# A change to a kernel

A Trainium2 kernel in raw Bass. Each change is traced through the code before it is run; then its result is given, and at the end why.

## The inputs

From the reference program:

~~~python
D_MODEL = 1024
BATCH = 1
SEQ = 512
DEPTH = 1
MEM_LEN = 256
HD = 64
SB_HEADS = 8
FOX_HEADS = 8
MEM_HEADS = 4
MEM_HD = 128
D_SB = SB_HEADS * HD
D_FOX = FOX_HEADS * HD
D_MEM = MEM_HEADS * MEM_HD
N_BRANCH = 3
D_FF = 4 * D_MODEL
BLOCK_Q = 128
EPS = 1e-6
NEG_INF = -1e30
SPLITS = (D_SB, D_SB, D_SB, D_FOX, D_FOX, D_FOX, FOX_HEADS, D_MEM, N_BRANCH * D_MODEL)
D_IN = sum(SPLITS)
CHUNK = 64
A_HEADS = 8
A_DK = 128
A_DV = 128
A_QK = A_HEADS * A_DK
A_VW = A_HEADS * A_DV
CONV_K = 4
A_CONV_CH = 2 * A_QK + A_VW
B_HEADS = 16
B_DH = 64
B_W = B_HEADS * B_DH
BAND_CHUNKS = 8
BAND_LEN = (BAND_CHUNKS + 1) * CHUNK
MAX_REL = 256
N_REL = (CHUNK - 1) + MAX_REL + 1
M_HEADS = 4
M_DH = D_MODEL // M_HEADS
D_FF_2 = ((8 * D_MODEL + 3 * 256 - 1) // (3 * 256)) * 256
IN_SPLITS = (A_QK, A_QK, A_VW, A_VW, A_HEADS, A_HEADS, B_W, B_W, B_W, D_MODEL, D_MODEL)
N_IN = sum(IN_SPLITS)
_drawn_inputs = setup_inputs
def setup_inputs(seed=0):
    out = dict(first_inputs(seed))
    for name, value in second_inputs(seed + 1).items():
        if name != "x":
            out[name + "_2"] = value
    return out
def setup_inputs(seed=0):
    import zlib
    import numpy as np
    out = dict(_drawn_inputs(seed))
    spreads = {}
    factors = {'g_mix_norm': 5.003,
     'g_mem_norm': 8.0,
     'g_fox_q': 8.0,
     'g_fox_k': 8.0,
     'g_mem_q': 8.0,
     'g_mem_k': 8.0,
     'g_mlp_norm': 3.028,
     'norm_mix_2': 7.69,
     'head_norm_2': 8.0,
     'rel_bias_2': 3.099,
     'norm_xattn_2': 8.0,
     'norm_mem_2': 8.0,
     'norm_ffn_2': 19.347,
     'norm_final_2': 8.059}
    for name, (base, spread) in spreads.items():
        noise = np.random.default_rng([zlib.crc32(name.encode()), seed]).standard_normal(out[name].shape)
        drawn = base * np.exp(spread * noise) if base else spread * noise
        out[name] = __import__('jax').numpy.asarray(drawn.astype(out[name].dtype))
    for name, factor in factors.items():
        out[name] = (out[name] * factor).astype(out[name].dtype)
    return out
~~~

## The kernel

This version passes the check below. Parts that the changes do not touch are left out, as marked.

~~~python
from collections import Counter
from contextlib import ExitStack
from dataclasses import dataclass, field
import concourse.bass as bass
from concourse import mybir
F32 = mybir.dt.float32
F32R = mybir.dt.float32r
I32 = mybir.dt.int32
BF16 = mybir.dt.bfloat16
ACT = mybir.ActivationFunctionType
ALU = mybir.AluOpType
AX = mybir.AxisListType
T = 512
# ... lines 14 to 18 left out
UNIT = 8
NEG = -1e30
VECS = [("g_mix_norm", 8), ("g_mem_norm", 8), ("g_mlp_norm", 8), ("norm_mix_2", 8), ("norm_xattn_2", 8),
        ("norm_mem_2", 8), ("norm_ffn_2", 8), ("norm_final_2", 8), ("g_fox_q", 1), ("g_fox_k", 1),
        ("g_mem_q", 1), ("g_mem_k", 1), ("head_norm_2", 1), ("conv_w_2", 96),
        ("b_forget", 8), ("a_log_2", 8), ("dt_bias_2", 8)]
VOFF = {}
for _n, _w in VECS:
# ... lines 27 to 36 stand in the diff
    r, c = i[:, None], i[None, :]
    cf = np.zeros((128, NCF), np.float32)
    def put(name, a):
        cf[:, CF[name][0]:CF[name][0] + CF[name][1]] = a
    put("ident", r == c)
    put("ones", 1.0)
    put("nones", -1.0)
    put("pair", r // 64 == c // 64)
    put("ntri", np.where(r >= c, -1.0, 0.0))
    put("tri", r <= np.arange(896)[None, :] - 384)
    put("ctri", (r <= c) & (r // 64 == c // 64))
    put("cend", r // 64 == c // 64)
    lev = []
# ... lines 50 to 63 stand in the diff
    place: str
    freed: list
    bank: int = -1
    before: list = field(default_factory=list)
@dataclass(eq=False)
class Gemm:
    name: str
    col: int
# ... lines 72 to 89 left out
class Hand:
    def __init__(self, k, engine):
        self.k, self.engine, self.tail, self.waited = k, engine, None, {}
    def up(self, name, *keys, by=1):
        sem = SEM.get(name, name)
        n = self.k.count[sem] = self.k.count[sem] + by
        for key in keys:
            self.k.values[name, key] = n
        self.tail = name, n
        return self.k.sem(sem), by
# ... lines 100 to 105 left out
class Kernel:
    def __init__(self, nc, ctx, dram, values, tails):
        self.nc, self.ctx, self.dram, self.values, self.tails = nc, ctx, dram, values, tails
        self.count, self.sems, self.open = Counter(), {}, []
        self.first = not values
# ... lines 111 to 119 left out
    def at(self, name, key):
        return self.sem(name), 1 if self.first else self.values[name, key]
# ... lines 122 to 125 left out
    def cf(self, name, a=0, n=None):
        o, w = CF[name]
        return self.cft[:, o + a:o + a + (n or w)]
    def cb(self, name):
        o, w = CB[name]
        return self.cbt[:, o:o + w]
    def sb(self, name, shape, dt=F32):
        cm = self.nc.sbuf_tensor(name, shape, dt)
        self.open.append(cm)
        return cm.__enter__()
# ... lines 136 to 138 left out
    def allocate(self):
        sb, two = self.sb, range(2)
# ... lines 141 to 168 left out
    def allocate_block1(self):
        sb, two = self.sb, range(2)
# ... lines 171 to 196 left out
    def allocate_block2(self):
        sb, two = self.sb, range(2)
        self.ya = sb("ya", [128, 8, T])
        m1 = len(self.open)
        self.oa = sb("oah", [128, 8, T], F32R), sb("oal", [128, 8, T], F32R)
        self.cx = [sb(f"cx{i}", [128, T + 3]) for i in two]
# ... lines 203 to 218 stand in the diff
        self.bq, self.bk = [sb(f"bq{i}", [128, T]) for i in two], [sb(f"bk{i}", [128, T]) for i in two]
        self.bv, self.bvT = [sb(f"bv{i}", [128, 4, 128]) for i in two], sb("bvT", [128, T])
        self.band = [sb(f"band{i}", [128, T]) for i in range(4)]
        self.bd = {n: [sb(f"bd{n}{i}", [128, w]) for i in two] for n, w in (("p", T), ("pt", T), ("st", 4), ("zb", T))}
# ... lines 223 to 225 left out
    def allocate_xattn(self):
        sb, two = self.sb, range(2)
# ... lines 228 to 235 left out
def st(kind, what, *uses):
    return kind, what, uses
# ... lines 238 to 248 left out
def pipe(items):
    tail = None
    for g, n in items:
        yield from mix(*([g] if tail is None else [g, tail]))
        tail = n
# ... lines 254 to 295 left out
class Schedule:
# ... lines 297 to 299 left out
    def gemm(self, name, col, ks, src, ev, place, freed, n=T, extra=(), **a):
# ... lines 301 to 304 left out
    def proj(self, name, col, out, place, ph, scale=1.0):
        key = (name, col, 0)
# ... lines 307 to 341 left out
        for _ in range(3):
# ... lines 343 to 349 left out
        src = ("mem", w)
# ... lines 351 to 366 left out
    def residual(self, name, src, ks, ph=None, gain=None, free=None):
# ... lines 368 to 399 left out
        r, key = k.qr[s][:], ("w_in", col, 0)
# ... lines 401 to 467 left out
    def block1(self):
# ... lines 469 to 487 left out
        gcol = (3592, 4616, 5640)
# ... lines 489 to 510 left out
    def ff1(self):
        k = self.k
        yield [st("tables", None)]
        for c in range(4):
            for m in range(8):
                name, col, t = "w_ff_up", 1024 * c + 128 * m, 8 * c + m
# ... lines 517 to 522 left out
    def gdn_scalars(self):
# ... lines 524 to 529 left out
        ub, ub2 = Use("b7", [("gs_row", 0)]), Use("b6", [("gs_row", 1)])
        rows = [Use(f"gbc{h}", self.gbc_freed(h)) for h in range(2)]
# ... lines 532 to 579 left out
    def gdn_prep(self, h):
        u = {}
        U = lambda n, place, *freed: u.setdefault(n, Use(place, list(freed)))
# ... lines 583 to 585 left out
        side = [[st("gp_eg", (h, u), U("eg", "gRk", ("gp_egc", h), ("gp_qd", h))), self.decay(h, "incl", ("gp_pt", h))],
                [st("gp_qd", (h, u), U("egc", f"ceg{c}", *self.scan_freed(h)), U("qd", f"cqd{c}", *self.scan_freed(h)),
                    U("qk", "b2", ("gp_pt", h)), U("pt", f"cpt{c}", *self.scan_freed(h)))],
                [st("gp_rk", (h, u), U("ktr", "b2", ("gp_kd", h)), U("Rk", "gRk", ("pe_wt", h)), U("kd", f"ckd{c}", *self.scan_freed(h)))],
                [st("gp_rv", (h, u), U("vtr", "b2", ("gp_rv", h)), U("Rv", "gRv", ("pe_u", h)))]]
        if h < 6:
            r = Use(f"gbc{h % 2}", self.gbc_freed(h + 2))
            side[0].append(st("gdn_rows", (h + 2, r), r))
        yield [st("gp_kk", (h, u), u["kk"], u["LT"])]
        yield [st("gp_xy", (h, u), u["ltr"], u["X"], u["Y"])] + side[0]
        for n in range(1, 6):
            yield [st("gp_P", (h, n, u), U(("P", n), "b3", ("gp_P", (h, n))), U(("p1", n), "gP", ("pe_Y", (h, n))))] + (side[n] if n < 4 else [])
# ... lines 598 to 604 stand in the diff
        return st("decay", (h, mask, u), u)
    def scan_freed(self, h):
        return [("pe_po", (h, 7)), ("gc_u", (h, 7)), ("gc_s", (h, 6))]
    def gdn_scan(self, h):
        k, c = self.k, h % 2
        u = {"b6": Use("b6", [("gc_o", h)]), "S": Use(f"cs{c}", [("pe_po", (h, 7))]), "oT": Use("goT", [("sp_hi", ("oa", h)), ("sp_lo", ("oa", h))])}
        for _ in range(3):
# ... lines 612 to 626 left out
    def block2(self):
        k = self.k
        yield [st("lo_engine", "pool"), st("gdn_start", None)]
        yield from self.proj("w_in_2", 4096, k.goT, Use("goT", [("pe_small", "gdn")]), "mix2")
        yield from par(self.gdn_scalars(), self.gdn_proj(0))
        pre = {}
        def pre_gates(i):
            bufs = [(f"g{n}{i}", k.g3[i][n]) for n in "qkv"] + ([("gz2", k.gz[2]), ("gz0", k.gz[0])] if i else [])
# ... lines 635 to 641 stand in the diff
            if h >= 1:
                g.append(self.gdn_scan(h - 1))
            if h < 8:
                g.append(self.gdn_prep(h))
# ... lines 646 to 731 left out
        for kind, what, uses in steps:
# ... lines 733 to 772 left out
def tensor_program(k, pe):
    hand = Hand(k, "pe")
    at, up, fresh = k.at, hand.up, hand.fresh
    bank = [b[:] for b in k.banks]
    blk = [slice(128 * j, 128 * j + 128) for j in range(4)]
    def mm(out, w, r, start, stop):
        return pe.matmul(out, w, r, start=start, stop=stop, skip_group_check=True)
    def tr(out, in_):
        return pe.transpose(out, in_, k.cf("ident"))
    def free(use):
        for ref in use.before:
            if fresh(*ref):
                pe.wait_ge(*at(*ref))
# ... lines 786 to 795 left out
        if g.src in ("osb", "ofx", "ob"):
# ... lines 797 to 826 left out
    def rms(ph, use):
# ... lines 828 to 831 left out
        mm(bank[7], k.cf("ones"), k.acc[:], True, True).then_inc(*up("pe_rms", ph))
    def mem_rms(w, use):
        pe.wait_ge(*at("acc_add", (w, 7)))
        free(use)
        mm(bank[7][:, 0:NM], k.cf("ones"), (k.nm1, k.nm2)[w - 1][1][:], True, True).then_inc(*up("pe_nrms", w))
    def head_norm(o):
        pe.wait_ge(*at("hn_sq", o.no))
        free(o.u_bank)
        mm(bank[o.u_bank.bank][:, 0:o.n], o.ones, o.sq, True, True).then_inc(*up("pe_hn", o.no))
# ... lines 841 to 849 left out
    def sb_scores(o):
        p, pb, s2 = o.i, 64 * o.hh, o.i % 2
        reg = sb_regions(o)
        wait(("dve_ev", ("w_in", 128 * p, 0)), ("dve_ev", ("w_in", 512 + 128 * p, 0)), ("cb", 0))
# ... lines 854 to 869 left out
    def sb_values(o):
        pb = 64 * o.hh
# ... lines 872 to 879 left out
    def soft_bufs(o):
# ... lines 881 to 884 left out
        PT = k.sbA[o.hh][:, T:2 * T] if fox else k.bd["pt"][o.hh][:]
        return q, kk, v, P, PT
    def soft_scores(o, b):
        q, kk, _, _, _ = soft_bufs(o)
        pb, n, z = 64 * o.hh, 128 * b + 128, bank[2 + o.hh]
# ... lines 890 to 905 left out
    def soft_values(o, b):
        _, _, v, _, PT = soft_bufs(o)
        pb = 64 * o.hh
# ... lines 909 to 954 left out
    def gdn_cols(use):
# ... lines 956 to 959 left out
        mm(bank[7][:, 32:64], k.cf("cend"), a, False, True).then_inc(*up("pe_gcol", 0))
    def gdn_row(use, use2):
        free(use)
        for j in range(4):
            i = mm(bank[7][0:8, blk[j]], k.al[:, j, :], k.cf("ctri"), j == 0, True)
        i.then_inc(*up("pe_grow", 0))
        free(use2)
        pe.wait_ge(*at("gs_bl", 0))
        for j in range(4):
# ... lines 969 to 993 stand in the diff
        free(u[n + "tr"])
        for c in blk:
            i = tr(bank[2][:, c], k.g3[h % 2][n][:, c])
        i.then_inc(*up("pe_%str" % n, h))
# ... lines 998 to 1028 stand in the diff
        if n == 0:
            free(u["b6"])
            wait(("gp_qd", h), ("gp_pt", h), ("gp_kd", h), ("gp_u", h), ("gp_wt", h))
        uu = C["uu"][rows, :] if n else C["u"][rows, c]
        if n:
            pe.wait_ge(*at("gc_u", (h, n)))
        if n < 7:
            free(u["s", n])
            mm(bank[7][:, 128:256], C["kd"][rows, c], uu, True, True).then_inc(*up("pe_cs", (h, n)))
        mm(bank[6][:, col], uu, C["pt"][rows, at_:at_ + 64], n == 0, True).then_inc(*up("pe_po", (h, n)))
# ... lines 1039 to 1056 left out
        for use in uses:
# ... lines 1058 to 1064 left out
    for kind, a in k.order:
# ... lines 1066 to 1131 left out
def scalar_program(k, act):
    hand = Hand(k, "act")
    at, up, fresh = k.at, hand.up, hand.fresh
    bank = [b[:] for b in k.banks]
    def free(use):
        for ref in use.before:
            if fresh(*ref):
                act.wait_ge(*at(*ref))
# ... lines 1140 to 1145 left out
    def split_hi(u):
# ... lines 1147 to 1149 left out
        act.activation(k.whi[u % NSPLIT][:], k.stage[u % NSTAGE][:], ACT.Copy).then_inc(*up("whi", u))
# ... lines 1151 to 1161 left out
    def next_h(ph, i, gain, src_ref, h_free, uses):
        src = k.x[:, i, :]
        act.wait_ge(*at(*src_ref))
        if gain:
            if h_free:
                wait(("pe_w", h_free))
            act.activation(k.hh[:, i, :], src, ACT.Copy, scale=k.vec(gain, i)).then_inc(*up("h_hi", (ph, i)))
# ... lines 1169 to 1175 left out
    def rsqrt(out, ssq, scale, name, key, done, done_key):
        act.activation(out, ssq, ACT.Ln, scale=scale, bias=k.eps[:, 0:1]).then_inc(*up(name, key))
        act.wait_ge(*at(name, key))
        act.activation(out, out, ACT.Exp, scale=-0.5).then_inc(*up(done, done_key))
# ... lines 1180 to 1191 left out
    def mem_hi(w, i):
        tmp, hi = (k.nm1, k.nm2)[w - 1][2][i % 2], (k.mh1, k.mh2)[w - 1][0]
        act.wait_ge(*at("nout", (w, i)))
        act.activation(hi[:, i, :], tmp[:], ACT.Copy).then_inc(*up("sp_hi", (("mem", w), i)))
# ... lines 1196 to 1203 left out
    def turn(o):
# ... lines 1205 to 1207 left out
        src = bank[o.u_bank.bank][:, 0:128 * o.nb].rearrange("p (b c) -> p b c", c=128)
        act.activation(o.out, src, ACT.Copy).then_inc(*up("act_turn", o.no))
    def evict(g, place):
        a, o = g.a, bank[g.use.bank][:, 0:g.n]
        if g.ev == "copy":
# ... lines 1213 to 1215 left out
            act.activation(a["out"], o, ACT.Copy).then_inc(*up("act_ev", g.key))
# ... lines 1217 to 1221 left out
        elif g.ev == "up":
# ... lines 1223 to 1225 left out
            act.activation(k.u1[0][:, a["t"] % 16, :], a["b"][:], ACT.Copy).then_inc(*up("sp_hi", ("u1", a["t"])))
# ... lines 1227 to 1230 left out
        elif g.ev == "times":
# ... lines 1232 to 1234 left out
            act.activation(k.u2[0][:, a["t"] % 16, :], a["s"][:], ACT.Copy).then_inc(*up("sp_hi", ("u2", a["t"])))
    def merge(tag, m, A, ref):
# ... lines 1237 to 1240 left out
        act.activation((k.mg1 if tag == "b1" else k.mg2)[0][:, m, :], A, ACT.Copy).then_inc(*up("sp_hi", (mg, m)))
    wide = [512, 512, 256]
    def sb_log(o):
        A = k.sbA[o.hh][:]
        act.wait_ge(*at("sb_abs", o.no))
        act.activation(A, A, ACT.Exp, scale=-1.0).then_inc(*up("sb_e", o.no))
        act.wait_ge(*at("sb_e", o.no))
        act.activation(A, A, ACT.Ln, bias=1.0).then_inc(*up("sb_ln", o.no))
    def sb_weights(o):
# ... lines 1250 to 1252 left out
        for b in range(3):
            act.activation(W[:, 512 * b:512 * b + wide[b]], bank[2 + 3 * o.hh + b][:, 0:wide[b]], ACT.Exp).then_inc(*up("act_w", (o.no, b)))
    def out_hi(o):
        pb = 64 * o.hh
# ... lines 1257 to 1262 left out
        act.activation(hi[pb:pb + 64, o.i, :], src[pb:pb + 64, :], ACT.Copy).then_inc(*up("o_hi", (o.src, o.i, o.hh)))
    def soft_exp(o, b):
# ... lines 1265 to 1268 left out
        act.activation(P[:, 0:n], zb[:, 0:n], ACT.Exp, scale=0.125 if fox else 1.0, bias=s[:, 1:2], accum_out=s[:, 2:3]).then_inc(*up("sm_p", (o.no, b)))
    def soft_turn(o, b):
        n = 128 * b + 128
        PT = k.sbA[o.hh][:, T:T + n] if o.kind == "fox" else k.bd["pt"][o.hh][:, 0:n]
        free(o.uses["pt", b])
        act.wait_ge(*at("pe_pt", (o.no, b)))
        act.activation(PT, bank[4 + o.hh][:, 0:n], ACT.Copy).then_inc(*up("sm_t", (o.no, b)))
# ... lines 1276 to 1282 left out
    def pair_turn(n, u):
        for j in range(2):
            free(u["pt", j])
            wait(("mp_tr", n))
            act.activation(k.sbA[j][:, 2 * T:], half[j], ACT.Copy).then_inc(*up("mp_t", n))
    def pair_out(n, u):
        c = slice(256 * (n % 2), 256 * (n % 2) + 256)
        act.wait_ge(*at("mp_o", n))
        act.activation(k.om[0][:, n // 2, c], bank[7][:, 0:256], ACT.Copy).then_inc(*up("m_hi", (n // 2, n % 2)))
# ... lines 1292 to 1297 left out
    def cross_turn(i, b, u, n):
# ... lines 1299 to 1301 left out
        act.activation(k.xa["pt"][w][:, 0:NM], bank[4 + w][:, 0:NM], ACT.Copy).then_inc(*up("xa_t", (i, b)))
    def cross_out(i):
        wait(("pe_xo", (i, 1)), ("pe_xo", (i, 3)))
        for j in range(2):
            act.activation(k.o3[0][:, 2 * i + j, :], bank[6 + j], ACT.Copy).then_inc(*up("o_hi", ("o3", 2 * i + j)))
    def softplus(x, e, tag):
        act.wait_ge(*at("sp_abs", tag))
        act.activation(e[:], e[:], ACT.Exp, scale=-1.0).then_inc(*up("sp_e", tag))
        act.wait_ge(*at("sp_e", tag))
        act.activation(e[:], e[:], ACT.Ln, bias=1.0).then_inc(*up("sp_ln", tag))
    def forget_row(use):
        act.wait_ge(*at("pe_frow", 0))
        act.activation(k.fr[0:8, :], bank[use.bank][0:8, :], ACT.Copy, scale=-8.0).then_inc(*up("ff_row", 0))
    def gdn_in():
        softplus(k.al, k.ale, "al")
        act.activation(k.ea[:], k.vrow("a_log_2"), ACT.Exp).then_inc(*up("gs_ea", 0))
        softplus(k.be, k.bee, "be")
    def gdn_cols():
        flat = lambda t: t[:].rearrange("p b h -> p (b h)")
        act.wait_ge(*at("gs_bl", 0))
        act.activation(k.bcol[:], k.be[:], ACT.Exp).then_inc(*up("gs_bcol", 0))
        act.wait_ge(*at("pe_gcol", 0))
        act.activation(flat(k.gcol), bank[7][:, 0:32], ACT.Copy).then_inc(*up("gs_g", 0))
        act.wait_ge(*at("gs_er", 0))
        act.activation(flat(k.ercol), flat(k.ercol), ACT.Exp).then_inc(*up("gs_ercol", 0))
        act.wait_ge(*at("gs_bg", 0))
        act.activation(flat(k.bgcol), flat(k.bgcol), ACT.Exp).then_inc(*up("gs_bgcol", 0))
    def gdn_rows():
        act.wait_ge(*at("pe_grow", 0))
        act.activation(k.ya[0:8, 0, :], bank[7][0:8, :], ACT.Copy).then_inc(*up("gs_row", 0))
        act.wait_ge(*at("pe_grow", 1))
        act.activation(k.ya[0:8, 1, :], bank[6][0:8, :], ACT.Copy).then_inc(*up("gs_row", 1))
    def decay(h, mask, u):
        act.wait_ge(*at("dc_mask", (h, mask)))
        act.activation(k.gD, k.gD, ACT.Exp).then_inc(*up("decay", (h, mask)))
    def sigmoids(items, uses):
        for e, (n, g, buf, ref) in enumerate(items):
            free(uses[e])
            wait(ref)
            act.activation(k.ce[e][:], buf[:], ACT.Sigmoid).then_inc(*up("sig", (n, g)))
# ... lines 1342 to 1348 stand in the diff
        act.wait_ge(*at("pe_u", h))
# ... lines 1350 to 1356 stand in the diff
        act.activation(k.goT, bank[6], ACT.Copy).then_inc(*up("gc_o", h))
    def scan_hi(h):
        act.wait_ge(*at("gs_oz", h))
        act.activation(k.oa[0][:, h, :], k.goT, ACT.Copy).then_inc(*up("sp_hi", ("oa", h)))
    for kind, a in k.order:
# ... lines 1362 to 1439 left out
def vector_program(k, dve):
    hand = Hand(k, "dve")
    at, up, fresh = k.at, hand.up, hand.fresh
    bank = [b[:] for b in k.banks]
    r4 = lambda t: t.rearrange("p (b c) -> p b c", c=128)
    def free(use):
        for ref in use.before:
            if fresh(*ref):
                dve.wait_ge(*at(*ref))
# ... lines 1449 to 1452 left out
    def tt(out, a, b, op):
        return dve.tensor_tensor(out, a, b, op)
# ... lines 1455 to 1462 left out
    def split_lo(u):
        dve.wait_ge(*at("whi", u))
        tt(k.wlo[u % NSPLIT][:], k.stage[u % NSTAGE][:], k.whi[u % NSPLIT][:].bitcast(F32), ALU.subtract).then_inc(*up("wlo_dve", u))
# ... lines 1466 to 1468 left out
    def h_lo(ph, i, gain):
        dve.wait_ge(*at("h_hi", (ph, i)))
        stt(k.hl[:, i, :], k.x[:, i, :], k.vec(gain, i), k.hh[:, i, :].bitcast(F32), ALU.mult, ALU.subtract).then_inc(*up("h_lo", (ph, i)))
    def times_r(out, ps, scale):
        return stt(out, ps, scale, k.R[:], ALU.mult, ALU.mult)
    def evict(g):
# ... lines 1475 to 1483 left out
        elif g.ev == "branch":
# ... lines 1485 to 1488 left out
            tt(A if j == 0 else a["t"], o, a["s"], ALU.mult).then_inc(*up("dve_ev", g.key))
            if j:
                dve.wait_ge(*at("dve_ev", g.key))
                tt(A, A, a["t"], ALU.add).then_inc(*up("gt_add", (a["tag"], a["m"], j)))
        elif g.ev == "res":
            m = a["m"]
            dve.wait_ge(*at("pe_w", g.key))
            tt(k.x[:, m, :], o, k.x[:, m, :], ALU.add).then_inc(*up("dve_ev", g.key))
            if a["ph"] and a["gain"]:
                h_lo(a["ph"], m, a["gain"])
        elif g.ev == "up":
            free(g.uses[0])
            dve.wait_ge(*at("pe_w", g.key))
            stt(a["b"][:], o, 0.0, k.R[:], ALU.max, ALU.mult).then_inc(*up("dve_ev", g.key))
            dve.wait_ge(*at("dve_ev", g.key))
            tt(a["b"][:], a["b"][:], a["b"][:], ALU.mult).then_inc(*up("up_sq", a["t"]))
# ... lines 1505 to 1510 left out
        elif g.ev == "times":
# ... lines 1512 to 1515 left out
            tt(a["s"][:], a["g"][:], a["s"][:], ALU.mult).then_inc(*up("ff_prod", a["t"]))
    def merge(tag, m, A, ref):
        if tag == "a2":
            dve.wait_ge(*at(*ref))
            dve.tensor_copy(k.ya[:, m, :], A).then_inc(*up("gt_copy", m))
        elif tag == "b2":
            dve.wait_ge(*at(*ref))
            tt(A, A, k.ya[:, m, :], ALU.add).then_inc(*up("gt_ya", m))
    def mem_norm(w, i, gain):
# ... lines 1525 to 1530 left out
        stt(tmp[i % 2][:], x[:, i, :], k.vec(gain, i), r[:], ALU.mult, ALU.mult).then_inc(*up("nout", (w, i)))
    def head_norm(o):
# ... lines 1533 to 1535 left out
        stt(o.out, o.raw, o.gain, o.r, ALU.mult, ALU.mult).then_inc(*up("hn_out", o.no))
# ... lines 1537 to 1550 left out
    def sb_after(o, s):
        if 0 < s < 3:
# ... lines 1553 to 1555 left out
            tt(c, c, A[:, woff[s + 1]:woff[s + 1] + n - 128], ALU.add).then_inc(*up("sb_after", (o.no, s)))
    def out_lo(o):
        pb = 64 * o.hh
        src = bank[2 + 3 * o.hh] if o.kind == "sb" else bank[6]
        hi, lo = {"osb": k.osb, "ofx": k.ofx, "ob": k.ob}[o.src]
        dve.wait_ge(*at("o_hi", (o.src, o.i, o.hh)))
        tt(lo[pb:pb + 64, o.i, :], src[pb:pb + 64, :], hi[pb:pb + 64, o.i, :].bitcast(F32), ALU.subtract).then_inc(*up("o_lo", (o.src, o.i, o.hh)))
# ... lines 1563 to 1566 left out
    def soft_max(o, b):
# ... lines 1568 to 1577 left out
        dve.tensor_scalar(s[:, 1:2], s[:, 0:1], -0.125 if fox else -1.0, None, ALU.mult).then_inc(*up("sm_nm", (o.no, b)))
    def soft_scale(o, b):
# ... lines 1580 to 1584 left out
        dve.tensor_scalar(P[:, 0:n], P[:, 0:n], s[:, 3:4], None, ALU.mult).then_inc(*up("sm_n", (o.no, b)))
    def pair_max(n, u):
# ... lines 1587 to 1590 left out
        dve.tensor_scalar(k.mmst[:, 2:4], k.mmst[:, 0:2], -128 ** -0.5, None, ALU.mult).then_inc(*up("mp_nm", n))
    def pair_scale(n, u):
# ... lines 1593 to 1595 left out
        for j in range(2):
            P = k.sbW[j][:, 2 * T:]
            dve.tensor_scalar(P, P, k.mmst[:, 6 + j:7 + j], None, ALU.mult).then_inc(*up("mp_n", (n, j)))
    def pair_out(n, u):
        c = slice(256 * (n % 2), 256 * (n % 2) + 256)
        dve.wait_ge(*at("m_hi", (n // 2, n % 2)))
        tt(k.om[1][:, n // 2, c], bank[7][:, 0:256], k.om[0][:, n // 2, c].bitcast(F32), ALU.subtract).then_inc(*up("m_lo", (n // 2, n % 2)))
    def cross_max(i, b, u, n):
# ... lines 1604 to 1609 left out
        dve.tensor_scalar(s[:, 1:2], s[:, 0:1], -1 / 16, None, ALU.mult).then_inc(*up("xa_nm", (i, b)))
    def cross_scale(i, b, u, n):
# ... lines 1612 to 1616 left out
        dve.tensor_scalar(P, P, s[:, 3:4], None, ALU.mult).then_inc(*up("xa_n", (i, b)))
    def cross_out(i):
        for j in range(2):
            t = 2 * i + j
            dve.wait_ge(*at("o_hi", ("o3", t)))
            tt(k.o3[1][:, t, :], bank[6 + j], k.o3[0][:, t, :].bitcast(F32), ALU.subtract).then_inc(*up("o_lo", ("o3", t)))
# ... lines 1623 to 1628 left out
    def softplus_end(x, e, tag, name):
        dve.wait_ge(*at("sp_ln", tag))
        stt(x[:], x[:], 0.0, e[:], ALU.min, ALU.subtract).then_inc(*up(name, 0))
# ... lines 1632 to 1637 left out
    def gdn_in(use):
# ... lines 1639 to 1642 left out
        dve.tensor_scalar(k.al[:], k.al[:], -1.0, None, ALU.mult).then_inc(*up("gs_neg", 0))
# ... lines 1644 to 1648 left out
        tt(k.al[:], k.al[:], k.ea[:].unsqueeze(1).to_broadcast([128, 4, 8]), ALU.mult).then_inc(*up("gs_al", 0))
        softplus_abs(k.be, k.bee, "be")
        softplus_end(k.be, k.bee, "be", "gs_bl")
    def gdn_cols():
        flat = lambda t: t[:].rearrange("p b h -> p (b h)")
        dve.wait_ge(*at("gs_g", 0))
        tt(flat(k.ercol), bank[7][:, 32:64], flat(k.gcol), ALU.subtract).then_inc(*up("gs_er", 0))
        dve.wait_ge(*at("gs_bl", 0))
        tt(flat(k.bgcol), flat(k.gcol), flat(k.be), ALU.add).then_inc(*up("gs_bg", 0))
    def conv(n, h, part, use):
        j = "qkv".index(n)
        o, cx, c = k.g3[h % 2][n][:], k.cx[j % 2], 8 * j + h
        w = [k.vec("conv_w_2", 24 * x + c) for x in range(4)]
        if part == 0:
            free(use)
            wait(("dve_ev", ("w_in_2", 128 * c, 0)))
            dve.tensor_scalar(o, cx[:, 0:T], w[0], None, ALU.mult).then_inc(*up("conv", (n, h, 0)))
        for x in ((1,), (2, 3))[part]:
            dve.wait_ge(*at("conv", (n, h, x - 1)))
            stt(o, cx[:, x:x + T], w[x], o, ALU.mult, ALU.add).then_inc(*up("conv", (n, h, x), *([(n, h)] if x == 3 else [])))
# ... lines 1669 to 1691 stand in the diff
        dve.wait_ge(*at("gp_eg", h))
        dve.tensor_copy(C["eg"][:], k.gRk[:, 63:T:64]).then_inc(*up("gp_egc", h))
        free(u["qd"])
        wait(("hn_out", ("l2q", h)))
        tt(C["qd"][:], q[:], k.gRk, ALU.mult).then_inc(*up("gp_qd", h))
# ... lines 1697 to 1703 stand in the diff
        dve.wait_ge(*at("pe_ktr", h))
        tt(r4(k.gRk), r4(bank[2]), bc(k.bgcol, h), ALU.mult).then_inc(*up("gp_rk", h))
        free(u["kd"])
        tt(r4(k.gcell[h % 2]["kd"][:]), r4(bank[2]), bc(k.ercol, h), ALU.mult).then_inc(*up("gp_kd", h))
    def prep_rv(h, u):
        free(u["Rv"])
        dve.wait_ge(*at("pe_vtr", h))
        tt(r4(k.gRv), r4(bank[2]), bc(k.bcol, h), ALU.mult).then_inc(*up("gp_rv", h))
# ... lines 1712 to 1724 stand in the diff
        dve.wait_ge(*at("pe_cw", (h, n)))
        tt(C["uu"][rows, :], C["u"][rows, c], bank[7][rows, 0:128], ALU.subtract).then_inc(*up("gc_u", (h, n)))
    def scan_s(h, n, u):
        if n == 7:
            return
        C = k.gcell[h % 2]
# ... lines 1731 to 1739 left out
    def final():
        dve.wait_ge(*at("r", "fin"))
        for i in range(8):
            stt(k.fout[:, i, :], k.x[:, i, :], k.vec("norm_final_2", i), k.R[:], ALU.mult, ALU.mult).then_inc(*up("fo", i))
    for kind, a in k.order:
# ... lines 1745 to 1823 left out
def pool_program(k, pool):
    hand = Hand(k, "pool")
    at, up, fresh = k.at, hand.up, hand.fresh
    def free(use):
        for ref in use.before:
            if fresh(*ref):
                pool.wait_ge(*at(*ref))
# ... lines 1831 to 1834 left out
    def tt(out, a, b, op):
        return pool.tensor_tensor(out, a, b, op)
    def feed(i, engine):
        u = i + 1
        if engine == "pool" and u < k.units:
            pool.wait_ge(*at("whi", u))
            tt(k.wlo[u % NSPLIT][:], k.stage[u % NSTAGE][:], k.whi[u % NSPLIT][:].bitcast(F32), ALU.subtract).then_inc(*up("wlo_pool", u))
    def add_square(tag, i, acc, sq):
        if i:
# ... lines 1844 to 1846 left out
            tt(acc, acc, sq, ALU.add).then_inc(*up("acc_add", (tag, i)))
    def low(key, lo, src, hi):
        pool.wait_ge(*at("sp_hi", key))
        tt(lo, src, hi.bitcast(F32), ALU.subtract).then_inc(*up("sp_lo", key))
# ... lines 1851 to 1858 left out
            t = a["t"]
            low(("u2", t), k.u2[1][:, t % 16, :], a["s"][:], k.u2[0][:, t % 16, :])
    def merge(tag, m, A, ref):
        if tag != "a2":
# ... lines 1863 to 1873 stand in the diff
        pool.wait_ge(*at("sig", (n, g)))
        tt(buf[:], buf[:], k.ce[e][:], ALU.mult).then_inc(*up("silu", (n, g)))
    def scan_gate(h):
        wait(("silu", ("z", h)))
        pool.wait_ge(*at("hn_out", ("oa", h)))
        tt(k.goT, k.goT, k.gz[h % 3][:], ALU.mult).then_inc(*up("gs_oz", h))
        low(("oa", h), k.oa[1][:, h, :], k.goT, k.oa[0][:, h, :])
    for kind, a in k.order:
# ... lines 1882 to 1885 left out
        elif kind == "consts":
            pool.wait_ge(*at("ld_cb", 0))
            pool.tensor_copy(k.cbt[:], k.cbf[:]).then_inc(*up("cb", 0))
        elif kind == "nsq":
            w, i, _ = a
            add_square(w, i, (k.nm1, k.nm2)[w - 1][1][:], k.sqb[i % 2][:, 0:NM])
        elif kind == "nout":
            w, i, _ = a
# ... lines 1894 to 1905 left out
        elif kind == "band_load":
            h, _ = a
            pool.wait_ge(*at("ld_band%d" % (h % 4), h))
            pool.memset(k.band[h % 4][0:64, 0:64], NEG).then_inc(*up("band", h))
# ... lines 1910 to 1915 left out
def sync_program(k, sp):
    hand = Hand(k, "sp")
    at, up, fresh = k.at, hand.up, hand.fresh
    d = k.dram
    def load(out, in_, name, key=0):
        sp.dma_start(out, in_).then_inc(*up(name, key, by=16))
    def free(use):
        for ref in use.before:
            if fresh(*ref):
                sp.wait_ge(*at(*ref))
# ... lines 1926 to 1947 left out
    def spread(name, h, step, n):
        src = d[name][h:h + 1]
        return bass.AP(src.tensor, src.offset, [[step, 128], *n])
    for kind, a in k.order:
# ... lines 1952 to 1955 left out
        elif kind == "load_mem":
            if a == 1:
                sp.wait_ge(*at("cb", 0))
# ... lines 1959 to 1961 left out
        elif kind == "ff_row":
            sp.wait_ge(*at("ff_row", 0))
            load(d["rowsf"], k.fr[0:8, :], "st_frow")
        elif kind == "fox_rows":
            h, use = a
            if h == 0:
                stopped("sb")
                sp.wait_ge(*at("st_frow", 0))
            free(use)
            load(k.fb[h % 4][:], spread("rowsf", h, 0, [[1, T]]), "ld_fb%d" % (h % 4), h)
# ... lines 1972 to 1985 stand in the diff
                stopped("band")
            free(use)
            load(k.band[h % 4][:], spread("toep", h, 1, [[1, T]]), "ld_band%d" % (h % 4), h)
        elif kind == "final":
            for i in range(8):
                sp.wait_ge(*at("fo", i))
                load(d["out"][:, i, :], k.fout[:, i, :], "st_out")
            sp.wait_ge(*at("st_out", 0))
def build(nc, ctx, dram, values, tails, walled=None):
# ... lines 1995 to 1998 left out
    for kind, a in k.order:
        if kind == "feed":
            k.lo_sem[a[0] + 1] = "wlo_" + a[1]
    dram["wall"] = walled or nc.dram_tensor("in_wall", (k.units, 128, UNIT * 128), F32, kind="ExternalInput").ap()
# ... lines 2003 to 2009 left out
def kernel(**inputs):
# ... lines 2011 to 2018 left out
    for name, w in VECS:
# ... lines 2020 to 2024 left out
        elif name in ("g_fox_q", "g_fox_k"):
            cols.append(np.concatenate([a.reshape(64, 1)] * 2, 0))
        else:
            cols.append(a.reshape(w, 128).T)
    arrays["vecs"] = np.ascontiguousarray(np.concatenate(cols, 1))
    rb = g["rel_bias_2"]
    arrays["toep"] = np.ascontiguousarray(np.concatenate([np.repeat(rb[:, 0:1], 64, 1), rb, np.repeat(rb[:, 319:320], 256, 1)], 1))
    values, tails = {}, {}
    for _ in range(2):
        nc = bacc.Bacc("TRN2", target_bir_lowering=False, num_devices=1)
# ... lines 2035 to 2041 stand in the diff
    wall = np.zeros((units, 128, UNIT, 128), np.float32)
    for n, (name, i, c) in enumerate(order):
        wall[n // UNIT, :, n % UNIT, :] = g[name][0][128 * i:128 * i + 128, c:c + 128]
    arrays["wall"] = wall.reshape(units, 128, UNIT * 128)
    r = run_bass_kernel_spmd(nc, [{"in_" + n: a for n, a in arrays.items()}], core_ids=[0])
    y = r.results[0]["out_y"]
    return np.ascontiguousarray(y.transpose(1, 0, 2).reshape(1024, 512).T)[None]
~~~

## The check

Each version is built for the chip and then run in the instruction-level simulator with its race detector on. The run must end, and the outputs must be finite and agree with the reference within bounds. A version can fail by a data race, a semaphore race, a deadlock, NaN or inf, wrong values, a read of memory that it has not written, or a refusal by the build. The simulator fills memory that was never written with NaN and refuses most reads of bytes that still belong to an earlier tile.

## Change 1, to the kernel above

~~~diff
--- before.py
+++ after.py
@@ -27,10 +27,11 @@
     VOFF[_n] = sum(w for _, w in VECS[:len(VOFF)])
 NVEC = sum(w for _, w in VECS)
 CF = {"ident": (0, 128), "ones": (128, 128), "nones": (256, 128), "pair": (384, 128), "ntri": (512, 128),
-      "tri": (640, 896), "ctri": (1536, 128), "cend": (1664, 128), "lev": (1792, 6 * 128), "first": (2560, 128)}
-NCF = 2560 + 128
-CB = {"ident": (0, 128), "strict": (128, 128), "causal": (256, 128), "incl": (384, 512), "chunk": (896, 512)}
-NCB = 1408
+      "tri": (640, 896), "ctri": (1536, 128), "cend": (1664, 128), "lev": (1792, 6 * 64), "first": (2176, 64),
+      "eye": (2240, 64)}
+NCF = 2240 + 64
+CB = {"ident": (0, 128), "strict": (128, 128), "causal": (256, 128), "incl": (384, 256), "chunk": (640, 256)}
+NCB = 896
 def constants():
     import numpy as np
     i = np.arange(128)
@@ -50,14 +51,15 @@
     for n in range(6):
         s = 1 << n
         lev.append((r // (2 * s) == c // (2 * s)) & (r // s % 2 == 1) & (c // s % 2 == 0))
-    put("lev", np.concatenate(lev, 1))
-    put("first", lev[0].T)
+    put("lev", np.concatenate([a[:, 0:64] | a[:, 64:128] for a in lev], 1))
+    put("first", lev[0].T[:, 0:64] | lev[0].T[:, 64:128])
+    put("eye", r % 64 == c[:, 0:64])
     cb = np.zeros((128, NCB), np.float32)
     cb[:, 0:128] = r == c
     cb[:, 128:256] = np.where(r >= c, NEG, 0.0)
     cb[:, 256:384] = np.where(c > r, NEG, 0.0)
-    cb[:, 384:896] = np.tile(np.where((c >= r) & (r // 64 == c // 64), 0.0, NEG), (1, 4))
-    cb[:, 896:1408] = np.tile(np.where((c > r) & (r // 64 == c // 64), 0.0, NEG), (1, 4))
+    cb[:, 384:640] = np.tile(np.where(c[:, 0:64] >= r % 64, 0.0, NEG), (1, 4))
+    cb[:, 640:896] = np.tile(np.where(c[:, 0:64] > r % 64, 0.0, NEG), (1, 4))
     return cf, cb
 @dataclass(eq=False)
 class Use:
@@ -203,16 +205,18 @@
         self.ce = [sb(f"ce{i}", [128, T]) for i in two]
         self.g3 = [{n: sb(f"g{n}{i}", [128, T]) for n in "qkv"} for i in two]
         self.gz = [sb(f"gz_{i}", [128, T]) for i in range(3)]
-        self.gcell = [{n: sb(f"c{n}{i}", [128, T]) for n in ("qd", "pt", "kd", "u", "wt")} for i in two]
+        self.gcell = [{n: sb(f"c{n}{i}", [128, T]) for n in ("qd", "kd", "u", "wt")} for i in two]
         for i, c in enumerate(self.gcell):
             c["s"], c["uu"], c["eg"] = sb(f"cs{i}", [128, 128]), sb(f"cuu{i}", [128, 128]), sb(f"ceg{i}", [128, 8])
-        self.gbc = [sb(f"gbc{i}", [128, 2, T]) for i in two]
+            c["pt"] = sb(f"cpt{i}", [128, 256])
+        self.gbc = [sb(f"gbc{i}", [128, 2 * T]) for i in two]
         self.al, self.be, self.ea = sb("al", [128, 4, 8]), sb("be", [128, 4, 8]), sb("ea", [128, 8])
         self.ale, self.bee = sb("ale", [128, 4, 8]), sb("bee", [128, 4, 8])
         self.bcol, self.bgcol, self.ercol = (sb(n, [128, 4, 8]) for n in ("bcol", "bgcol", "ercol"))
         self.gcol = sb("gcol", [128, 4, 8])
-        self.gD, self.gL, self.gRv, self.gRk, self.gX, self.gY, self.gP, self.goT = (self.ya[:, i, :] for i in range(8))
-        self.a2buf = [self.gcell[i][n][:] for n in ("qd", "pt", "kd") for i in two]
+        self.gRv, self.gRk, self.goT = (self.ya[:, i, :] for i in (2, 3, 7))
+        self.gD, self.gL, self.gX, self.gY, self.gP = (self.ya[:, i, 0:256] for i in (0, 1, 4, 5, 6))
+        self.a2buf = [self.gcell[i][n][:] for n in ("qd", "u", "kd") for i in two]
         self.close(m1)
         self.ob = sb("obh", [128, 8, T], F32R), sb("obl", [128, 8, T], F32R)
         m3 = len(self.open)
@@ -598,7 +602,7 @@
             yield [st("gp_Y", (h, n, u), *([U(("Xb", n), "b5", ("gp_X", (h, n)))] if n < 5 else []),
                       U(("Yb", n), "b4", ("gp_Y", (h, n))))]
         tail = [self.decay(h + 1, "chunk", ("gp_lt", h + 1))] if h < 7 else []
-        yield tail + [st("gp_uw", (h, u), U("ub", "b3", ("gp_u", h)), U("wb", "b4", ("gp_wt", h)),
+        yield tail + [st("gp_uw", (h, u), U("ub", "b3", ("gp_u", h)), U("wb", "b4", ("gp_wt", h)), U("wb2", "b5", ("gp_wt", h)),
                          U("u", f"cu{c}", *self.scan_freed(h)), U("wt", f"cwt{c}", *self.scan_freed(h)))]
     def decay(self, h, mask, freed):
         u = Use("gD", [freed])
@@ -635,7 +639,7 @@
             for m, (place, b) in enumerate(bufs, 3 * i):
                 pre[m, 0] = b[:], place
                 yield from self.gate("w_in_2", 7184 + 128 * m, b[:], Use(place, []), "mix2")
-        yield [st("none", None, Use("gD", [("st_rows", 0)]), Use("gL", [("st_rows", 0)]))]
+        yield [st("none", None, *(Use(n, [("st_rows", 0)]) for n in ("gD", "gL")))]
         yield [self.decay(0, "chunk", ("gp_lt", 0))]
         for h in range(9):
             g = []
@@ -969,25 +973,32 @@
             mm(bank[6][0:8, blk[j]], k.al[:, j, :], k.cf("ctri"), j == 0, False)
             i = mm(bank[6][0:8, blk[j]], k.be[:, j, :], k.cf("ident"), False, True)
         i.then_inc(*up("pe_grow", 1))
-    def four(out, w, r, name, key):
-        for c in blk:
-            i = mm(out[:, c], w[:, c], r[:, c], c is blk[0], True)
+    rows = [slice(0, 64), slice(64, 128)]
+    chunks = [(b, f, slice(64 * b, 64 * b + 64), slice(128 * b + 64 * f, 128 * b + 64 * f + 64)) for b in range(4) for f in range(2)]
+    def each(out, w, r, name, key):
+        for b, f, c, _ in chunks:
+            i = mm(out[rows[f], c], w[rows[f], c], r[rows[f], c], b == 0, True)
         i.then_inc(*up(name, key))
     def prep_kk(h, u):
         kt = k.g3[h % 2]["k"][:]
         wait(("hn_out", ("l2k", h)))
         free(u["kk"])
-        four(bank[4], kt, kt, "pe_kk", h)
+        for b, f, c, t in chunks:
+            i = mm(bank[4][rows[f], c], kt[:, t], kt[:, t], b == 0, True)
+        i.then_inc(*up("pe_kk", h))
     def prep_lt(h, u):
         pe.wait_ge(*at("gp_lt", h))
         free(u["ltr"])
-        for c in blk:
-            i = tr(bank[3][:, c], k.gL[:, c])
+        for b, f, c, _ in chunks:
+            i = mm(bank[3][rows[f], c], k.gL[rows[f], c], k.cf("eye")[rows[f], :], b == 0, True)
         i.then_inc(*up("pe_ltr", h))
     def prep_qk(h, u):
+        kt, qt = k.g3[h % 2]["k"][:], k.g3[h % 2]["q"][:]
         wait(("hn_out", ("l2q", h)))
         free(u["qk"])
-        four(bank[2], k.g3[h % 2]["k"][:], k.g3[h % 2]["q"][:], "pe_qk", h)
+        for b, f, c, t in chunks:
+            i = mm(bank[2][rows[f], c], kt[:, t], qt[:, t], b == 0, True)
+        i.then_inc(*up("pe_qk", h))
     def prep_tokens(h, u, n):
         if n == "v":
             wait(("silu", ("v", h)))
@@ -998,31 +1009,37 @@
     def prep_P(h, n, u):
         pe.wait_ge(*at("gp_x0", h) if n == 1 else at("gp_X", (h, n - 1)))
         free(u["P", n])
-        four(bank[3], k.gL, k.gX, "pe_P", (h, n))
+        each(bank[3], k.gL, k.gX, "pe_P", (h, n))
     def prep_Y(h, n, u):
         pe.wait_ge(*at("gp_P", (h, n)))
         wait(("gp_y0", h) if n == 1 else ("gp_Y", (h, n - 1)))
         if n < 5:
             free(u["Xb", n])
-            four(bank[5], k.gY, k.gP, "pe_X", (h, n))
+            each(bank[5], k.gY, k.gP, "pe_X", (h, n))
         free(u["Yb", n])
-        four(bank[4], k.gP, k.gY, "pe_Y", (h, n))
+        each(bank[4], k.gP, k.gY, "pe_Y", (h, n))
     def prep_uw(h, u):
         pe.wait_ge(*at("gp_Y", (h, 5)))
         wait(("gp_rv", h))
         free(u["ub"])
-        four(bank[3], k.gY, k.gRv, "pe_u", h)
+        for b, f, c, _ in chunks:
+            i = mm(bank[3][rows[f], blk[b]], k.gY[rows[f], c], k.gRv[rows[f], blk[b]], b == 0, True)
+        i.then_inc(*up("pe_u", h))
         wait(("gp_rk", h))
         free(u["wb"])
-        four(bank[4], k.gRk, k.gY, "pe_wt", h)
+        free(u["wb2"])
+        for b, f, c, _ in chunks:
+            i = mm(bank[4 + f][:, c], k.gRk[rows[f], blk[b]], k.gY[rows[f], c], b == 0, True)
+        i.then_inc(*up("pe_wt", h))
     def scan_places(h, n):
         C, b, pb = k.gcell[h % 2], n // 2, 64 * (n % 2)
-        return C, slice(pb, pb + 64), blk[b], slice(64 * n, 64 * n + 64), 128 * b + pb
+        return C, slice(pb, pb + 64), blk[b], slice(64 * n, 64 * n + 64), 64 * b
     def scan_w(h, n, u):
         C, rows, c, col, _ = scan_places(h, n)
         wait(("gc_s", (h, n - 1)))
         free(u["w", n])
-        mm(bank[7][rows, 0:128], C["wt"][:, col], C["s"][:], True, True).then_inc(*up("pe_cw", (h, n)))
+        w = C["wt"][:, 256 * (n % 2) + 64 * (n // 2):256 * (n % 2) + 64 * (n // 2) + 64]
+        mm(bank[7][rows, 0:128], w, C["s"][:], True, True).then_inc(*up("pe_cw", (h, n)))
         mm(bank[6][:, col], C["s"][:], C["qd"][:, col], False, False)
     def scan_s(h, n, u):
         C, rows, c, col, at_ = scan_places(h, n)
@@ -1342,7 +1359,7 @@
     def prep_eg(h, u):
         free(u["eg"])
         act.wait_ge(*at("ld_gbc%d" % (h % 2), h))
-        act.activation(k.gRk, k.gbc[h % 2][:, 0, :], ACT.Exp).then_inc(*up("gp_eg", h))
+        act.activation(k.gRk, k.gbc[h % 2][:, 0:T], ACT.Exp).then_inc(*up("gp_eg", h))
     def prep_uw(h, u):
         C = k.gcell[h % 2]
         free(u["u"])
@@ -1350,7 +1367,8 @@
         act.activation(C["u"][:], bank[3], ACT.Copy).then_inc(*up("gp_u", h))
         free(u["wt"])
         act.wait_ge(*at("pe_wt", h))
-        act.activation(C["wt"][:], bank[4], ACT.Copy).then_inc(*up("gp_wt", h))
+        act.activation(C["wt"][:, 0:256], bank[4][:, 0:256], ACT.Copy).then_inc(*up("gp_wt", h))
+        act.activation(C["wt"][:, 256:], bank[5][:, 0:256], ACT.Copy).then_inc(*up("gp_wt", h))
     def scan_out(h, u):
         free(u["oT"])
         act.wait_ge(*at("pe_po", (h, 7)))
@@ -1669,23 +1687,25 @@
     def bc(col, h):
         return col[:, :, h:h + 1].to_broadcast([128, 4, 128])
     def const4(name, n=0):
-        return k.cf(name, 128 * n, 128).unsqueeze(1).to_broadcast([128, 4, 128])
+        return k.cf(name, 64 * n, 64).unsqueeze(1).to_broadcast([128, 4, 64])
+    def c4(t):
+        return t.rearrange("p (b c) -> p b c", c=64)
     def prep_lt(h, u):
         free(u["LT"])
         dve.wait_ge(*at("decay", (h, "chunk")))
         dve.wait_ge(*at("pe_kk", h))
-        tt(k.gL, bank[4], k.gD, ALU.mult).then_inc(*up("gp_lt", h))
+        tt(k.gL, bank[4][:, 0:256], k.gD, ALU.mult).then_inc(*up("gp_lt", h))
     def prep_xy(h, u):
         free(u["Y"])
         wait(("gp_lt", h))
-        tt(r4(k.gY), r4(k.gL), const4("first"), ALU.mult).then_inc(*up("gp_y", h))
+        tt(c4(k.gY), c4(k.gL), const4("first"), ALU.mult).then_inc(*up("gp_y", h))
         dve.wait_ge(*at("gp_y", h))
-        tt(r4(k.gY), const4("ident"), r4(k.gY), ALU.subtract).then_inc(*up("gp_y0", h))
+        tt(c4(k.gY), const4("eye"), c4(k.gY), ALU.subtract).then_inc(*up("gp_y0", h))
         free(u["X"])
         dve.wait_ge(*at("pe_ltr", h))
-        tt(r4(k.gX), r4(bank[3]), const4("lev"), ALU.mult).then_inc(*up("gp_x", h))
+        tt(c4(k.gX), c4(bank[3][:, 0:256]), const4("lev"), ALU.mult).then_inc(*up("gp_x", h))
         dve.wait_ge(*at("gp_x", h))
-        tt(r4(k.gX), const4("ident"), r4(k.gX), ALU.subtract).then_inc(*up("gp_x0", h))
+        tt(c4(k.gX), const4("eye"), c4(k.gX), ALU.subtract).then_inc(*up("gp_x0", h))
     def prep_qd(h, u):
         C, q = k.gcell[h % 2], k.g3[h % 2]["q"]
         free(u["egc"])
@@ -1697,7 +1717,7 @@
         free(u["pt"])
         dve.wait_ge(*at("decay", (h, "incl")))
         dve.wait_ge(*at("pe_qk", h))
-        tt(C["pt"][:], bank[2], k.gD, ALU.mult).then_inc(*up("gp_pt", h))
+        tt(C["pt"][:], bank[2][:, 0:256], k.gD, ALU.mult).then_inc(*up("gp_pt", h))
     def prep_rk(h, u):
         wait(("gs_bgcol", 0))
         free(u["Rk"])
@@ -1712,13 +1732,13 @@
     def prep_P(h, n, u):
         free(u["p1", n])
         dve.wait_ge(*at("pe_P", (h, n)))
-        tt(r4(k.gP), r4(bank[3]), const4("lev", n), ALU.mult).then_inc(*up("gp_P", (h, n)))
+        tt(c4(k.gP), c4(bank[3][:, 0:256]), const4("lev", n), ALU.mult).then_inc(*up("gp_P", (h, n)))
     def prep_Y(h, n, u):
         if n < 5:
             dve.wait_ge(*at("pe_X", (h, n)))
-            tt(k.gX, k.gX, bank[5], ALU.subtract).then_inc(*up("gp_X", (h, n)))
+            tt(k.gX, k.gX, bank[5][:, 0:256], ALU.subtract).then_inc(*up("gp_X", (h, n)))
         dve.wait_ge(*at("pe_Y", (h, n)))
-        tt(k.gY, k.gY, bank[4], ALU.subtract).then_inc(*up("gp_Y", (h, n)))
+        tt(k.gY, k.gY, bank[4][:, 0:256], ALU.subtract).then_inc(*up("gp_Y", (h, n)))
     def scan_u(h, n, u):
         C, pb = k.gcell[h % 2], 64 * (n % 2)
         rows, c = slice(pb, pb + 64), slice(128 * (n // 2), 128 * (n // 2) + 128)
@@ -1863,11 +1883,12 @@
             hi, lo = k.mg1 if tag == "b1" else k.mg2
             low(("mg1" if tag == "b1" else "mg2", m), lo[:, m, :], A, hi[:, m, :])
     def decay(h, mask, u):
-        r4 = lambda t: t.rearrange("p (b c) -> p b c", c=128)
-        gj = k.gcol[:, :, h:h + 1].to_broadcast([128, 4, 128])
+        c4 = lambda t: t.rearrange("p (b c) -> p b c", c=64)
+        gj = k.gcol[:, :, h:h + 1].to_broadcast([128, 4, 64])
+        o = T + 256 if mask == "chunk" else T
         free(u)
         wait(("gs_g", 0), ("ld_gbc%d" % (h % 2), h))
-        tt(r4(k.gD), r4(k.gbc[h % 2][:, 1 if mask == "chunk" else 0, :]), gj, ALU.subtract).then_inc(*up("dc_sub", (h, mask)))
+        tt(c4(k.gD), c4(k.gbc[h % 2][:, o:o + 256]), gj, ALU.subtract).then_inc(*up("dc_sub", (h, mask)))
         pool.wait_ge(*at("dc_sub", (h, mask)))
         tt(k.gD, k.gD, k.cb(mask), ALU.add).then_inc(*up("dc_mask", (h, mask)))
     def silu(n, g, buf, e):
@@ -1972,14 +1993,22 @@
         elif kind == "gs_rows":
             sp.wait_ge(*at("gs_row", 0))
             sp.wait_ge(*at("gs_row", 1))
-            load(d["rows"], k.ya[0:8, 0:2, :], "st_rows")
+            load(d["rows"], k.ya[0:8, 0, :], "st_rows")
+            for f in range(2):
+                for r in range(2):
+                    src = k.ya[0:8, r, :].rearrange("p (b f j) -> p f b j", f=2, j=64)[:, f]
+                    load(d["rowsc"][:, f, r, :, :], src, "st_rows")
         elif kind == "gdn_rows":
             h, use = a
             if h == 0:
                 stopped("gdn")
                 sp.wait_ge(*at("st_rows", 0))
             free(use)
-            load(k.gbc[h % 2][:], spread("rows", h, 0, [[T, 2], [1, T]]), "ld_gbc%d" % (h % 2), h)
+            load(k.gbc[h % 2][:, 0:T], spread("rows", h, 0, [[1, T]]), "ld_gbc%d" % (h % 2), h)
+            for f in range(2):
+                src = d["rowsc"][h, f]
+                row = bass.AP(src.tensor, src.offset, [[0, 64], [1, T]])
+                load(k.gbc[h % 2][64 * f:64 * f + 64, T:2 * T], row, "ld_gbc%d" % (h % 2), h)
         elif kind == "band_load":
             h, use = a
             if h == 0:
@@ -2035,7 +2064,8 @@
         with ExitStack() as ctx:
             dram = {n: nc.dram_tensor("in_" + n, a.shape, F32, kind="ExternalInput").ap() for n, a in arrays.items()}
             dram["rowsf"] = nc.dram_tensor("rowsf", (8, T), F32, kind="Internal").ap()
-            dram["rows"] = nc.dram_tensor("rows", (8, 2, T), F32, kind="Internal").ap()
+            dram["rows"] = nc.dram_tensor("rows", (8, T), F32, kind="Internal").ap()
+            dram["rowsc"] = nc.dram_tensor("rowsc", (8, 2, 2, 4, 64), F32, kind="Internal").ap()
             dram["out"] = nc.dram_tensor("out_y", (128, 8, T), F32, kind="ExternalOutput").ap()
             order = build(nc, ctx, dram, values, tails)
     units = (len(order) + UNIT - 1) // UNIT
~~~

### Trace

1. Hunks in order.
- Constants: `lev` is 6 * 64 wide, `first` and new `eye` are 64 wide; `incl` and `chunk` are 256 wide.
- Allocation: `pt` is [128,256], `gbc` is [128,1024], gD/gL/gX/gY/gP are 256-column views of `ya`; gRv, gRk move to `ya` slots 2, 3; `a2buf` takes "u" for "pt".
- `gp_uw` gains `U("wb2","b5",("gp_wt",h))`; the "none" step is restyled.
- PE: `four` becomes `each`, 64×64 matmuls on `rows[f]`, banks 3, 4, 5, and loops of their own in `prep_kk`, `prep_qk` and `prep_uw`; `prep_lt` becomes a matmul with `eye`; `wt` is split over banks 4 and 5; scan offsets change.
- ACT: `prep_eg` slice; two `gp_wt` copies.
- DVE, Pool: 256-wide forms.
- SP: five stores on `st_rows`, three loads on `ld_gbc`; DRAM `rowsc`.

2. `ya` aliases. The old order gave gD=0, gL=1, gRv=2, gRk=3, gX=4, gY=5, gP=6, goT=7. The new tuples give gRv=2, gRk=3, goT=7 and gD, gL, gX, gY, gP = 0, 1, 4, 5, 6. The slots are identical, so the "gD"/"gL" uses freed by `st_rows` still cover the rows staged in `ya[0:8,0:2]`.

3. DMA counts. `up` overwrites `values[name,key]` at each call, and `at` reads the value left by the first build. `st_rows` key 0 ends at 5×16 = 80, the full count. For `ld_gbc0`: h=0 gives 48, h=2 gives 96, h=4 gives 144, h=6 gives 192. Can h=2's increments help meet the wait of 48? Its loads stand after `free(use)` on `gbc_freed`, whose body is left out; the readers `gp_eg` and `dc_sub` keep their names. The three loads write columns 0:512, then partitions 0:64 and 64:128 of columns 512:1024, which are disjoint. Only full counts are waited for.

4. `rowsc` layout. Token t = 128b+64f+j. `rowsc[h,f,r,b,j]` receives `ya[h,r,t]`, with runs of 64 contiguous elements on both sides. `rowsc[h,f]` is 2×4×64 = 512 contiguous floats, broadcast to partitions 64f..64f+63. Columns T:T+256 hold r=0, columns T+256:2T hold r=1. `decay` takes `o = T+256` for "chunk", formerly row 1, and `T` for "incl", formerly row 0. `gcol[p,b,h]` belongs to token 128b+p, whose chunk half is f = p//64. The mask `c[:,0:64] >= r % 64` is the diagonal block of the old mask. All of `rowsc` is written before the wait for 80.

5. Written-bits in `prep_kk`. Order: (b0,f0) start on partitions 0:64, columns 0:64; (b0,f1) start on partitions 64:128; then b=1..3 without start. The Trainium skill, "PSUM — Partial Sum Buffer", states that a start clears the bank's bits only on the quadrants written, and that a non-start matmul overwrites where the bit is clear. So (b0,f1) leaves quadrants 0–1 alone, and (b3,f1) overwrites columns 192:256 of quadrants 2–3. Each cell is written once after its clear. The same pattern holds for `prep_qk`, `each`, `prep_lt` and the `u` loop (columns `blk[b]`, all 512 covered). For `wt`, bank 4+f gets its start at b=0 on all 128 partitions.

6. Row tiles in one bank. In `each`, f=0 reads SBUF partitions 0:64 and writes PSUM partitions 0:64; f=1 reads 64:128 and writes 64:128 of the same bank, back to back with only queue order. Is this a collision? The same page quotes the vendor guide that different row tiles cannot access one bank at once, and measures the error for different row tiles writing one bank × quadrant. Here the two tiles write quadrants 0–1 and 2–3, so no bank × quadrant is shared. The page's rule guards by bank × quadrant, with the whole bank as the simple version. Consecutive b on the same f use the same row tile. For `wt` both row tiles write all four quadrants, and there the code sends them to `bank[4 + f]`, separate banks. What remains is a detector that guards by the whole bank; that risk is real but not shown by the printed lines.

7. Row tile changes between groups. Bank 4 is written by `pe_Y (h,5)` with f=1 on partitions 64:128, then by `wt` with f=0 on all partitions. Between them stand `pe.wait_ge(gp_Y (h,5))`, which follows DVE's wait on `pe_Y`. Bank 5: `free(u["wb2"])` waits for the previous user's `gp_X (h,4)`. The next "b5" use waits for `gp_wt`, whose value is that of the second copy, the one reading bank 5. Both banks are closed by these waits. The construction of `before` is left out.

8. Tile positions. `prep_kk`: K=128 from partition 0, M=64, output at 0 or 64. `each`: both operands start at 64f, output at 64f. `wt`: operands at 64f, M=128, output at 0. The Trainium skill, "TensorE: Matmul & The Clock Gate", requires the tile position to match start partitions among 0/32/64/96, and these do. The DVE operands that the diff edits all start at partition 0 with at most one PSUM input. Pool touches SBUF alone.

9. Values. `prep_lt`: lhsT = gL block [64,64], rhs = `eye[rows[f]]` with `r % 64 == c`, so the output is gL block transposed. `lev[n]` blocks have size 2s ≤ 64, so they are block-diagonal and the OR of halves folds them exactly; `const4("lev", n)` offsets 64n for n ≤ 5 stay within 384. `u`: gY block transposed times `gRv[rows[f], blk[b]]` gives [64,128], the old product with its zero off-blocks dropped. `wt`: [128,64] per chunk lands in `C["wt"]` column 256f+64b. `scan_w` reads `256*(n%2)+64*(n//2)`: n=1 gives 256, n=4 gives 128, n=7 gives 448, matching (b,f) = (0,1), (2,0), (3,1). `pt[rows, 64b:64b+64]`: n=7 reads partitions 64:128, columns 192:256, inside the tile and written by `gp_pt`.

10. ACT copies. Both follow `free(u["wt"])` and the wait on `pe_wt`, raised by the last matmul; matmuls complete in program order per the TensorE page. The second `gp_wt` value covers the first, as `up` counts one semaphore incremented by each copy. Consumers wait for the final count.

11. Unwritten reads. Every reader of gD, gL, gX, gY, gP uses 256 columns, and every PSUM read in the `prep_*` functions was narrowed to 0:256 except bank 3 for `u` and bank 2 for the token transposes, which are fully written. `cb("incl")` and `cb("chunk")` are 256 wide. Other users of `cf("first")` or `cf("lev")` would be in left-out lines.

12. `a2buf` now aliases `cu0`/`cu1`, [128,512] as needed. Are the place names of its uses still "cpt"? Those schedule lines are left out. In the printed scan code `C["u"]` is read by `gc_u`, `pe_po` and, at n=0, `pe_cs`; `gc_u` and `pe_po` are in `scan_freed`, the same list that frees `cpt`, and `pe_po` follows `pe_cs` on PE. SBUF use shrinks.

13. Weighing. No fault follows from the printed lines. The riskiest new access is the pair of row tiles writing one bank in `each`, closed by `out[rows[f], c]` placing them on disjoint quadrants, and by `bank[4 + f]` where the quadrants would be shared. A whole-bank conflict rule is the remaining way to fail, as a data race. The forecast is a pass.

Verdict before the run: it passes the check (chance of passing: 70 in 100).

### Result

The version passed the check. It also gave the right result on a Trainium2 chip.

## Why change 1 passed

A near version failed with a data race:

~~~text
PsumBankConflict: PSUM bank conflict (core 0): PE WRITE(bank4) and the earlier PE WRITE(bank4) both use PSUM bank 4, partitions 0-31, and nothing orders them: the earlier instruction is PE instruction #4395 and engine PE is only synchronized with PE instructions through #4385. PSUM collision: two Tensor Engine matmuls from different row tiles (stationary operands at SBUF partitions 0 and 64, tiling mode 64x128) write the same PSUM bank quadrant (partitions 0-127 and 0-127) without ordering. The PE array runs different row tiles of one tiling mode concurrently; on trn2 this is NRT error 1004 (PSUM_COLLISION) at 4 or more fp32 columns per matmul and silently wrong sums at 1-2 columns.
[cut]
~~~

From that version to this one:

~~~diff
--- before.py
+++ after.py
@@ -603,5 +603,5 @@
                       U(("Yb", n), "b4", ("gp_Y", (h, n))))]
         tail = [self.decay(h + 1, "chunk", ("gp_lt", h + 1))] if h < 7 else []
-        yield tail + [st("gp_uw", (h, u), U("ub", "b3", ("gp_u", h)), U("wb", "b4", ("gp_wt", h)),
+        yield tail + [st("gp_uw", (h, u), U("ub", "b3", ("gp_u", h)), U("wb", "b4", ("gp_wt", h)), U("wb2", "b5", ("gp_wt", h)),
                          U("u", f"cu{c}", *self.scan_freed(h)), U("wt", f"cwt{c}", *self.scan_freed(h)))]
     def decay(self, h, mask, freed):
@@ -1028,6 +1028,7 @@
         wait(("gp_rk", h))
         free(u["wb"])
-        for b, f, c, t in chunks:
-            i = mm(bank[4][:, t], k.gRk[rows[f], blk[b]], k.gY[rows[f], c], b == 0 and f == 0, True)
+        free(u["wb2"])
+        for b, f, c, _ in chunks:
+            i = mm(bank[4 + f][:, c], k.gRk[rows[f], blk[b]], k.gY[rows[f], c], b == 0, True)
         i.then_inc(*up("pe_wt", h))
     def scan_places(h, n):
@@ -1038,5 +1039,6 @@
         wait(("gc_s", (h, n - 1)))
         free(u["w", n])
-        mm(bank[7][rows, 0:128], C["wt"][:, col], C["s"][:], True, True).then_inc(*up("pe_cw", (h, n)))
+        w = C["wt"][:, 256 * (n % 2) + 64 * (n // 2):256 * (n % 2) + 64 * (n // 2) + 64]
+        mm(bank[7][rows, 0:128], w, C["s"][:], True, True).then_inc(*up("pe_cw", (h, n)))
         mm(bank[6][:, col], C["s"][:], C["qd"][:, col], False, False)
     def scan_s(h, n, u):
@@ -1366,5 +1368,6 @@
         free(u["wt"])
         act.wait_ge(*at("pe_wt", h))
-        act.activation(C["wt"][:], bank[4], ACT.Copy).then_inc(*up("gp_wt", h))
+        act.activation(C["wt"][:, 0:256], bank[4][:, 0:256], ACT.Copy).then_inc(*up("gp_wt", h))
+        act.activation(C["wt"][:, 256:], bank[5][:, 0:256], ACT.Copy).then_inc(*up("gp_wt", h))
     def scan_out(h, u):
         free(u["oT"])
~~~

The rule stands in the message and in the Trainium skill, "PSUM — Partial Sum Buffer": matmuls from different row tiles of one tiling mode must not write one bank × quadrant without ordering. The change brings row tiles into the matmul loops of `each`, `prep_lt` and `prep_uw`, with operands at `rows[f]`, partitions 0 and 64.

In `each`, `prep_lt` and the `pe_u` loop the output is also `rows[f]`, so f=0 writes quadrants 0–1 and f=1 writes quadrants 2–3. The `pe_wt` loop is where it could break: the stationary operand `k.gRk[rows[f], blk[b]]` is 64×128, so both tiles write all 128 partitions.

The near version sent both to `bank[4][:, t]`, back to back on the PE queue with no wait. Its message names bank 4, stationary operands at partitions 0 and 64, tiling mode 64x128 and outputs on partitions 0-127, which fits this loop; #4385 and #4395 are not mapped to lines, so the message does not say which f=0 and f=1 matmuls of the loop are the pair. Disjoint columns `t` do not help. That version on a chip: not run.

The line that keeps it right is `mm(bank[4 + f][:, c], ...)`: one bank per row tile, each started at `b == 0`. `U("wb2", "b5", ("gp_wt", h))` and `free(u["wb2"])` order bank 5, and the two copies and the offset `256 * (n % 2) + 64 * (n // 2)` follow the new layout.

The trace in hindsight. Step 6 decided it, separating the loops on disjoint quadrants from `wt`, closed by `bank[4 + f]`; step 7 closed the reuse of banks 4 and 5. Step 1 is false in one word: gRv and gRk do not move, they stood in `ya` slots 2 and 3 before the change, as step 2 shows. The pass settles the doubt of steps 6 and 13: the detector did not guard by whole bank, and the message speaks of a bank quadrant. Steps 3 (`gbc_freed`), 7 (`before`), 11 (other users of `first` and `lev`) and 12 (place names) rested on left-out lines. Step 10 rested on `up` counting one semaphore, with the Activation queue's order uncited. The run raised no fault at these places.

To carry over. When a change splits matmuls over operands at partitions 0 and 64, list the bank and output quadrants of each row tile. Where the stationary operand is 128 columns wide both tiles write every quadrant, and in one tiling mode they need separate banks, or a wait or an explicit drain between them, whatever their columns.
